# A change to a kernel

A Trainium2 kernel in Tile for eight cores. Each change is traced through the code before it is run; then its result is given, and at the end why.

## The inputs

From the reference program:

~~~python
D_MODEL = 2048
BATCH = 1
SEQ = 512
DEPTH = 1
D_MIX = D_MODEL
D_CONV = D_MIX // 2
CONV_WIDTH = 3
N_HEADS = 8
HEAD_DIM = 128
D_ATTN = N_HEADS * HEAD_DIM
N_KV_HEADS = 2
GQA_GROUP = N_HEADS // N_KV_HEADS
D_KV = N_KV_HEADS * HEAD_DIM
N_BRANCH = 3
CMP_LEN = 32
CMP_STRIDE = 16
CMP_HIDDEN = 256
SLC_LEN = 64
N_SLC = 16
WINDOW = 512
Q_BLOCK = 128
ROPE_THETA = 10000.0
D_FF = 4 * D_MODEL
EPS = 1e-6
FORCE_BONUS = 1e4
D_IN = 3 * D_CONV + D_ATTN + 2 * N_BRANCH * D_KV + N_BRANCH * N_HEADS
kernel_name = "hybrid_shortconv_nsa_adaln_block"
_drawn_inputs = setup_float32
def setup_float32(seed: int = 0) -> dict:
    key = jax.random.key(0)
    ks = jax.random.split(key, 24)
    f32 = jnp.float32
    def nrm(k, shape, s):
        return jax.random.normal(k, shape, f32) * s
    L = DEPTH
    return {
        "x": nrm(ks[0], (BATCH, SEQ, D_MODEL), 1.0),
        "c": nrm(ks[1], (BATCH, D_MODEL), 1.0),
        "w_ada": nrm(ks[2], (L, D_MODEL, 6 * D_MODEL), 0.5 * D_MODEL ** -0.5),
        "b_ada": nrm(ks[3], (L, 6 * D_MODEL), 0.02),
        "norm1_g": 1.0 + nrm(ks[4], (L, D_MODEL), 0.02),
        "w_in": nrm(ks[5], (L, D_MODEL, D_IN), D_MODEL ** -0.5),
        "conv_w": nrm(ks[6], (L, CONV_WIDTH, D_CONV), CONV_WIDTH ** -0.5),
        "conv_b": nrm(ks[7], (L, D_CONV), 0.02),
        "cmp_pe_k": nrm(ks[8], (L, CMP_LEN, HEAD_DIM), 0.1),
        "cmp_pe_v": nrm(ks[9], (L, CMP_LEN, HEAD_DIM), 0.1),
        "cmp_w1_k": nrm(ks[10], (L, CMP_LEN * HEAD_DIM, CMP_HIDDEN), (CMP_LEN * HEAD_DIM) ** -0.5),
        "cmp_w2_k": nrm(ks[11], (L, CMP_HIDDEN, HEAD_DIM), CMP_HIDDEN ** -0.5),
        "cmp_w1_v": nrm(ks[12], (L, CMP_LEN * HEAD_DIM, CMP_HIDDEN), (CMP_LEN * HEAD_DIM) ** -0.5),
        "cmp_w2_v": nrm(ks[13], (L, CMP_HIDDEN, HEAD_DIM), CMP_HIDDEN ** -0.5),
        "gnorm_conv_g": 1.0 + nrm(ks[14], (L, D_CONV), 0.02),
        "gnorm_attn_g": 1.0 + nrm(ks[15], (L, D_ATTN), 0.02),
        "w_out": nrm(ks[16], (L, D_MIX, D_MODEL), D_MIX ** -0.5),
        "norm2_g": 1.0 + nrm(ks[17], (L, D_MODEL), 0.02),
        "w_ff1": nrm(ks[18], (L, D_MODEL, D_FF), D_MODEL ** -0.5),
        "w_ff2": nrm(ks[19], (L, D_FF, D_MODEL), D_FF ** -0.5),
        "normf_g": 1.0 + nrm(ks[20], (D_MODEL,), 0.02),
    }
def setup_float32(seed=0):
    import zlib
    import numpy as np
    out = dict(_drawn_inputs(seed))
    spreads = {}
    factors = {'norm1_g': 7.133,
     'conv_b': 191.53,
     'cmp_pe_k': 8.0,
     'cmp_pe_v': 13.234,
     'gnorm_conv_g': 112.316,
     'gnorm_attn_g': 109.901,
     'norm2_g': 18.091,
     'normf_g': 24.011}
    for name, (base, spread) in spreads.items():
        noise = np.random.default_rng([zlib.crc32(name.encode()), seed]).standard_normal(out[name].shape)
        drawn = base * np.exp(spread * noise) if base else spread * noise
        out[name] = __import__('jax').numpy.asarray(drawn.astype(out[name].dtype))
    for name, factor in factors.items():
        out[name] = (out[name] * factor).astype(out[name].dtype)
    return out
def setup_inputs():
    return {k: jnp.asarray(v).astype(jnp.bfloat16) for k, v in setup_float32(0).items()}
~~~

## The kernel

This version passes the check below. Parts that the changes do not touch are left out, as marked.

~~~python
import numpy as np
import ml_dtypes
import concourse.bass as bass
from concourse import mybir
BF = mybir.dt.bfloat16
F32 = mybir.dt.float32
FP = mybir.dt.float16
ALU = mybir.AluOpType
ACT = mybir.ActivationFunctionType
AX = mybir.AxisListType
EPS = 1e-6
ALL = [list(range(8))]
EIGHT = ("core_a", "core_b", "hbm")
def input_shard_spec():
    return {
        "norm1_g": (None, EIGHT),
        "norm2_g": (None, EIGHT),
        "conv_w": (None, None, EIGHT),
        "conv_b": (None, EIGHT),
        "gnorm_conv_g": (None, EIGHT),
        "gnorm_attn_g": (None, EIGHT),
        "normf_g": (EIGHT,),
# ... lines 23 to 47 left out
def kernel(tc, ins, outs):
    nc = tc.nc
    V, S, G, P, SP = nc.vector, nc.scalar, nc.gpsimd, nc.tensor, nc.sync
    out = outs[0]
    ET = mybir.EngineType
# ... lines 53 to 65 left out
    def spd(after=None, **kw):
        d = SP.dma_start(**kw)
        prev = after or (last[-1] if last else None)
        if prev is not None:
            tc.add_manual_dep(
                d.ins, prev.ins.name,
                mybir.DependencyInfo(mybir.DependencyClass.NoSync, mybir.DependencyReason.SCHED_ONLY),
                reason="issue order",
            )
        last.append(d)
        return d
    def wload(o, i, depth=3):
        ins_ = spd(out=o, in_=i)
        if len(chain) >= depth:
            tc.add_manual_dep(
                ins_.ins,
                chain[-depth].ins.name,
                mybir.DependencyInfo(mybir.DependencyClass.Sync, mybir.DependencyReason.DATA),
                reason="dma depth",
            )
        chain.append(ins_)
        return ins_
    def hold(load, until):
        tc.add_manual_dep(
            load.ins, until.ins.name,
            mybir.DependencyInfo(mybir.DependencyClass.Sync, mybir.DependencyReason.DATA),
            reason="exchange first",
        )
    pending = []
    def fill(ns):
        t = 0
        while pending and t < ns:
            try:
                t += next(pending[0])
            except StopIteration:
                pending.pop(0)
    def drain(gen):
        if gen in pending:
            while pending[0] is not gen:
                fill(1)
            while pending and pending[0] is gen:
                fill(1)
# ... lines 108 to 111 left out
    ):
        def ps(tag, shape, dt=F32):
            n = {"mm": 2, "s": 3, "t": 2, "o": 1}[tag]
            return PS.tile(shape, dt, tag=tag, bufs=n, name="ps_" + tag)
        ident = K.tile([128, 128], BF, name="ident")
        idf = K.tile([128, 128], F32, name="idf")
        cc = K.tile([128, 2], F32, name="cc")
        mhalf = K.tile([128, 4], F32, name="mhalf")
        ones = K.tile([128, 1], BF, name="ones")
        wff1 = K.tile([128, 16, 1024], BF, name="wff1")
        vec = K.tile([128, 40], F32, name="vec")
        xo = K.tile([128, 4, 256], BF, name="xo")
        g12 = K.tile([128, 2, 256], BF, name="g12")
        nfB = K.tile([128, 256], F32, name="nfB")
        m2 = K.tile([128, 4], F32, name="m2")
        e1 = K.tile([128, 8, 4], F32, name="e1")
        hb = K.tile([128, 4 * 8 * 259], BF, name="hb")
        hT = hb[:, 0:8192].bitcast(FP).rearrange("p (k t) -> p k t", k=16)
        h2T = hb[:].rearrange("p (c r f) -> p c r f", c=4, r=8)
        h2p = [K.tile([128, 259], BF, name=f"h2p{c}") for c in range(4)]
        x1b = [K.tile([128, 256], BF, name=f"x1b{c}") for c in range(4)]
        sc = K.tile([128, 16], FP, name="sc")
        jk2 = K.tile([128, 256], BF, name="jk2")
# ... lines 135 to 138 left out
        def rsq(o, ss, scale, tmp):
            V.tensor_scalar(out=tmp, in0=ss, scalar1=scale, scalar2=EPS, op0=ALU.mult, op1=ALU.add)
            G.tensor_tensor(out=o, in0=tmp, in1=mhalf[:, 0 : o.shape[-1]], op=ALU.pow)
        with tc.sbuf_pool(name="early", bufs=1) as E, tc.sbuf_pool(name="wk", bufs=2) as W:
            tab = E.tile([128, 1280], FP, name="tab")
            msk = E.tile([128, 256], BF, name="msk")
# ... lines 145 to 148 left out
            ycA = E.tile([128, 8, 516], BF, name="ycA")
            yaA = [E.tile([128, 8, 129], BF, name=f"yaA{c}") for c in range(4)]
            wgA = E.tile([128, 8, 48], BF, name="wgA")
            kvA = E.tile([128, 8, 512], FP, name="kvA")
            hidA = E.tile([128, 8, 62], F32, name="hidA")
            xnA = E.tile([128, 2, 8, 512], FP, tag="b16", bufs=2, name="xnA")
# ... lines 155 to 162 left out
            def ag(o, i, pat="R p f -> S p R f", a2a=False):
                s = sem.pop(0)
                kw = dict(rearrange=pat) if a2a else dict(repeat=pat)
                inc = cc1.remote_dma_broadcast_einops(o, i, remote_sem=s, **kw)
                cc1.wait_inc(s, inc, acquire=[o])
            crow = E.tile([16, 128], BF, name="crow")
            rows1 = E.tile([14, 128], BF, name="rows1")
            rowsP = E.tile([16, 128], BF, name="rowsP")
            rows3 = E.tile([10, 128], BF, name="rows3")
            ada1 = E.tile([128, 16, 2, 256], BF, tag="b16", bufs=2, name="ada")
            xs = E.tile([128, 2, 512], BF, name="xs")
            xnS = E.tile([128, 2, 512], FP, name="xnS")
            pairF = E.tile([128, 128], F32, name="pairF")
            asrc = ins["w_ada"][0, :, :].rearrange("(k p) (j m) -> p k j m", p=128, j=6)
            S.dma_start(out=ident[:], in_=d_msk[:, 256:384])
            S.dma_start(out=crow[:], in_=ins["c"][0, :].rearrange("(k p) -> k p", p=128))
            warm = E.tile([128, 4], F32, name="warm")
            S.activation(warm[:], mhalf[:], ACT.Tanh)
            S.dma_start(out=rows1[12:14, :], in_=ins["norm1_g"][0, :].rearrange("(k p) -> k p", p=128))
            bsrc = ins["b_ada"][0, :].rearrange("(j s h m) -> h s j m", j=6, s=8, h=2)
            for h in range(2):
                S.dma_start(out=rows1[6 * h : 6 * h + 6, :], in_=bsrc[h, bass.ds(pidA, 1), :, :])
            spd(out=tab[:], in_=d_tab[:, :])
            pidS = SP.partition_id()
            for h in range(2):
                spd(
                    out=xs[64 * h : 64 * h + 64, :, :],
                    in_=ins["x"][0, bass.ds(pidS * 64, 64), :].rearrange("t (q h c) -> h t q c", q=2, h=2)[h],
                )
            def ada_load(t, js):
                for kh in range(2):
                    for n, j in js:
                        wload(
                            t[:, 8 * kh : 8 * kh + 8, n, :],
                            asrc[:, 8 * kh : 8 * kh + 8, j, bass.ds(pidS * 256, 256)],
                        )
            ada_load(ada1, [(0, 0), (1, 1)])
            wgp = E.tile([128, 2, 24], BF, name="wgp")
            spd(
                out=wgp[:],
                in_=ins["w_in"][0, bass.ds(pidS * 256, 256), 5632:5656].rearrange("(h p) n -> p h n", p=128),
            )
            wsrc = ins["w_in"][0, :, :].rearrange("(k p) n -> p k n", p=128)
            wkv = E.tile([128, 16, 256], BF, tag="w8", bufs=2, name="wkv")
            fsel = pidS // 2 + pidS // 5 + pidS // 7
            wkv_ = []
            for kh in range(2):
                wkv_ += [None]
                wkv_[kh] = wload(wkv[:, 8 * kh : 8 * kh + 8, :], wsrc[:, 8 * kh : 8 * kh + 8, bass.ds(4096 + fsel * 256, 256)])
            spd(out=cc[:], in_=d_cc[bass.ds(pidS, 1), :, :].rearrange("o p f -> (o p) f"))
            wqc = [E.tile([128, 16, 128], BF, tag="wqc", bufs=4, name=f"wqc{n}") for n in range(4)]
            wload(wqc[0][:], wsrc[:, :, bass.ds(3072 + pidS * 128, 128)])
            isk = (pidS // 2) % 2 == 0
            isv = (pidS // 2) % 2 == 1
            cond_a = {}
            def needs(inst, key):
                for d in cond_a[key]:
                    tc.add_manual_dep(
                        inst.ins, d.ins.name,
                        mybir.DependencyInfo(mybir.DependencyClass.Sync, mybir.DependencyReason.DATA),
                        reason="loaded under a condition",
                    )
            def either(key, out_, k_, v_):
                a_ = spd(out=out_, in_=k_, cond=isk)
                b_ = spd(after=last[-2], out=out_, in_=v_, cond=isv)
                cond_a.setdefault(key, []).append(a_)
                tc.declare_no_dep(b_.ins, a_.ins, reason="only one of the two runs")
            spd(out=msk[:], in_=d_msk[:, 0:256])
            either("pe", rowsP[:], ins["cmp_pe_k"][0, :, :], ins["cmp_pe_v"][0, :, :])
            cw1 = E.tile([128, 16, 256], BF, tag="w8", bufs=2, name="cw1")
            for kh in range(2):
                either(
                    "cw1",
                    cw1[:, 8 * kh : 8 * kh + 8, :],
                    *[
                        ins[nm][0, :, :].rearrange("(l p) n -> p l n", p=128)[:, 8 * kh : 8 * kh + 8, :]
                        for nm in ("cmp_w1_k", "cmp_w1_v")
                    ],
                )
            spd(out=rows3[0:2, :], in_=ins["norm2_g"][0, :].rearrange("(k p) -> k p", p=128))
            spd(out=rows3[2:5, :], in_=ins["conv_w"][0, :, :])
            spd(out=rows3[5:6, :], in_=ins["conv_b"][:, :])
            spd(out=rows3[6:7, :], in_=ins["gnorm_conv_g"][:, :])
            spd(out=rows3[7:8, :], in_=ins["gnorm_attn_g"][:, :])
            spd(out=rows3[8:10, :], in_=ins["normf_g"][:].rearrange("(k p) -> k p", p=128))
            wb_ = []
            for n, off in ((1, 1024), (2, 2048)):
                for kh in range(2):
                    wb_ += [None]
                    wb_[-1] = wload(
                        wqc[n][:, 8 * kh : 8 * kh + 8, :],
                        wsrc[:, 8 * kh : 8 * kh + 8, bass.ds(off + pidS * 128, 128)],
                    )
            for kh in range(2):
                wload(wqc[3][:, 8 * kh : 8 * kh + 8, :], wsrc[:, 8 * kh : 8 * kh + 8, bass.ds(pidS * 128, 128)])
            cw2 = E.tile([128, 2, 2, 128], BF, name="cw2")
            for n, nm in enumerate(("cmp_w2_k", "cmp_w2_v")):
                spd(out=cw2[:, n, :, :], in_=ins[nm][0, :, :].rearrange("(t p) n -> p t n", p=128))
            ada2 = E.tile([128, 16, 1, 256], BF, tag="b16", bufs=2, name="ada2")
            ada_load(ada2, [(0, 2)])
            wout = E.tile([128, 16, 256], BF, tag="w8", bufs=2, name="wout")
            wosrc = ins["w_out"][0, :, :].rearrange("(k p) n -> p k n", p=128)
            for kh in (1, 0):
                wload(wout[:, 8 * kh : 8 * kh + 8, :], wosrc[:, 8 * kh : 8 * kh + 8, :])
            spd(
                out=xo[:], in_=ins["x"][0, :, bass.ds(pidS * 256, 256)].rearrange("(c p) m -> p c m", p=128)
            )
            ada3 = E.tile([128, 16, 2, 256], BF, tag="b16", bufs=2, name="ada3")
            ada_load(ada3, [(0, 3), (1, 4)])
            wff1_ = []
            f1src = ins["w_ff1"][0, :, :].rearrange("(k p) n -> p k n", p=128)
            for mp in range(4):
                for kh in range(2):
                    wff1_ += [None]
                    wff1_[-1] = wload(
                        wff1[:, 8 * kh : 8 * kh + 8, 256 * mp : 256 * mp + 256],
                        f1src[:, 8 * kh : 8 * kh + 8, 256 * mp : 256 * mp + 256],
                        depth=1 if mp < 2 else 2,
                    )
            def b_of(j):
                return vec[:, j : j + 7 : 6]
            def gemv(t, pg, ns=(0, 1)):
                for kt in range(16):
                    for n in ns:
                        for h in range(2):
                            P.matmul(
                                pg[:, 2 * (n - ns[0]) + h : 2 * (n - ns[0]) + h + 1],
                                lhsT=t[:, kt, n, h * 128 : (h + 1) * 128], rhs=sc[:, kt : kt + 1],
                                start=(kt == 0 and n == ns[0] and h == 0),
                                stop=(kt == 15 and n == ns[-1] and h == 1),
                            )
                            yield 33
            def steps(g, n=1000):
                for _ in range(n):
                    if next(g, None) is None:
                        return
            jk = E.tile([128, 2, 512], BF, tag="jkz", name="jk")
            sab = E.tile([128, 2], F32, name="sab")
            rr = E.tile([128, 1], F32, name="rr")
            tmp1 = E.tile([128, 1], F32, name="tmp1")
# ... lines 303 to 306 left out
            def modulate(kt):
# ... lines 308 to 311 left out
                if kt % 4 == 3:
                    S.activation(
                        dst, src, ACT.Identity, bias=e1[:, R, 2 + h : 3 + h], scale=e1[:, R, h : h + 1]
                    )
                else:
                    V.tensor_scalar(
                        out=dst, in0=src, scalar1=e1[:, R, h : h + 1],
                        scalar2=e1[:, R, 2 + h : 3 + h], op0=ALU.mult, op1=ALU.add,
                    )
            pc = ps("t", [128, 16], BF)
            P.transpose(pc[:], crow[:], ident[0:16, 0:16])
            cT = E.tile([128, 16], F32, name="cT")
            V.tensor_copy(cT[:], pc[:])
            th = E.tile([128, 16], F32, name="th")
            S.activation(th[:], cT[:], ACT.Tanh, scale=0.5)
            V.tensor_scalar(out=th[:], in0=th[:], scalar1=0.5, scalar2=0.5, op0=ALU.mult, op1=ALU.add)
            V.tensor_tensor(out=sc[:], in0=th[:], in1=cT[:], op=ALU.mult)
            S.activation(jk[:, 0, :], xs[:, 0, :], ACT.Square, accum_out=sab[:, 0:1])
# ... lines 330 to 337 left out
            dg = E.tile([128, 128], FP, name="dg")
# ... lines 339 to 351 left out
            e1p = E.tile([128, 4], F32, name="e1p")
            t1 = E.tile([128, 2], F32, name="t1")
            ge1 = gemv(ada1, pg)
            steps(ge1, 32)
            steps(ge1)
            V.tensor_tensor(out=e1p[:, 2:4], in0=pg[:, 0:2], in1=b_of(0), op=ALU.add)
            V.tensor_tensor(out=t1[:], in0=pg[:, 2:4], in1=b_of(1), op=ALU.add)
            e1done = V.scalar_tensor_tensor(
                out=e1p[:, 0:2], in0=t1[:], scalar=1.0, in1=vec[:, 12:14], op0=ALU.add, op1=ALU.mult
            )
            hold(wkv_[1], e1done)
            ag(e1[:], e1p[:])
            ag(xnA[:, 1, :, :], xnS[:, 1, :])
# ... lines 365 to 371 left out
            ckv = E.tile([128, 512], FP, tag="c1", name="ckv")
            skv = E.tile([128, 512], FP, tag="c2", name="skv")
            V.tensor_scalar(out=ckv[:], in0=cosT, scalar1=cc[:, 0:1], scalar2=cc[:, 1:2], op0=ALU.mult, op1=ALU.add)
            V.tensor_scalar(out=skv[:], in0=sinT, scalar1=cc[:, 0:1], scalar2=None, op0=ALU.mult)
            def projg(w, pm, k0=0, k1=16):
                for kt in range(k0, k1):
                    P.matmul(pm[:], lhsT=w(kt), rhs=hT[:, kt, :], start=(kt == 0), stop=(kt == 15))
                    yield 263
            def rope1(pm, scale):
                u = W.tile([128, 512], FP, name="u")
                S.activation(u[:], pm[:], ACT.Copy, scale=scale)
                return u
            def rope2(u, co, si, dst):
                pr = ps("t", [128, 512])
                P.matmul(pr[:], lhsT=rotM, rhs=u[:], start=True, stop=True)
                a = W.tile([128, 512], FP, bufs=1, name="ra")
                b = W.tile([128, 512], FP, bufs=1, name="rb")
                V.tensor_tensor(out=a[:], in0=u[:], in1=co, op=ALU.mult)
                V.tensor_tensor(out=b[:], in0=pr[:], in1=si, op=ALU.mult)
                return V.tensor_tensor(out=dst, in0=a[:], in1=b[:], op=ALU.add)
            kvS = E.tile([128, 8, 512], FP, name="kvS")
# ... lines 393 to 410 left out
            wg = E.tile([128, 16, 3], BF, name="wg")
# ... lines 412 to 415 left out
            Gt = E.tile([128, 2, 2, 32], FP, name="Gt")
            G.memset(Gt[:], 0.0)
            kvc = E.tile([128, 3, 512], FP, name="kvc")
# ... lines 419 to 425 left out
            def vec2():
                pv3 = ps("t", [128, 10], BF)
                P.transpose(pv3[:], rows3[:], ident[0:10, 0:10])
                V.tensor_copy(vec[:, 14:24], pv3[:])
# ... lines 430 to 436 left out
            qT = E.tile([128, 512], FP, name="qT")
            rope2(uq, cosT, sinT, qT[:])
            gate = E.tile([128, 4, 3], F32, name="gate")
            S.activation(gate[:], pgt[:], ACT.Tanh, scale=0.5)
            V.tensor_scalar(out=gate[:], in0=gate[:], scalar1=0.5, scalar2=0.5, op0=ALU.mult, op1=ALU.add)
            vm = E.tile([128, 1], F32, name="vm")
            V.tensor_scalar(out=vm[:], in0=cmpb[:, 0, 0:1], scalar1=0.0, scalar2=None, op0=ALU.is_ge)
            V.tensor_tensor(out=gate[:, 0, 0:1], in0=gate[:, 0, 0:1], in1=vm[:], op=ALU.mult)
            hidS = E.tile([128, 8, 62], F32, name="hidS")
            phs = []
            for t in range(2):
                ph = ps("t", [128, 93])
                for l in range(16):
# ... lines 450 to 453 left out
                    )
                    if t == 0 and l == 0:
                        needs(mm, "cw1")
                phs.append(ph)
                pec = E.tile([128, 1], F32, name=f"pec{t}")
                V.tensor_copy(pec[:], ph[:, 62:63])
                for g in range(2):
                    V.tensor_scalar(
                        out=hidS[:, 4 * g : 4 * g + 4, 31 * t : 31 * t + 31],
                        in0=ph[:, 31 * g : 31 * g + 31].unsqueeze(1).to_broadcast([128, 4, 31]),
                        scalar1=pec[:], scalar2=None, op0=ALU.add,
                    )
            ag(hidA[:], hidS[:], "R p S f -> S p R f", a2a=True)
            ycp = E.tile([128, 516], BF, name="ycp")
            cv = {}
            def conv():
                pm = ps("mm", [128, 512])
                yield from projg(lambda kt: wqc[1][:, kt, :], pm)
                cv["uc"] = E.tile([128, 512], BF, tag="c1", name="ucs")
                S.copy(cv["uc"][:], pm[:])
                pm = ps("mm", [128, 512])
                yield from projg(lambda kt: wqc[2][:, kt, :], pm)
                cv["h"] = pm
                pm = ps("mm", [128, 512])
                yield from projg(lambda kt: wqc[3][:, kt, :], pm)
                cv["b"] = pm
            def conv1():
                vpad = E.tile([128, 514], BF, tag="c2", name="vpad")
                G.memset(vpad[:, 0:2], 0.0)
                V.tensor_tensor(out=vpad[:, 2:514], in0=cv["h"][:], in1=cv["uc"][:], op=ALU.mult)
                z = E.tile([128, 512], F32, tag="jkz", name="z")
                S.activation(z[:], vpad[:, 2:514], ACT.Identity, bias=vec[:, 19:20], scale=vec[:, 18:19])
                cv["z"], cv["v"] = z, vpad
            def conv2():
                z, vpad = cv["z"], cv["v"]
                for k in (1, 0):
                    V.scalar_tensor_tensor(
                        out=z[:], in0=vpad[:, k : k + 512], scalar=vec[:, 16 + k : 17 + k], in1=z[:],
                        op0=ALU.mult, op1=ALU.add,
                    )
            def conv3():
                z = cv["z"]
                V.tensor_tensor(out=z[:], in0=cv["b"][:], in1=z[:], op=ALU.mult)
                ysq = E.tile([128, 512], BF, tag="c1", name="ysq")
                S.activation(ysq[:], z[:], ACT.Square)
                V.tensor_scalar(out=ycp[:, 0:512], in0=z[:], scalar1=vec[:, 20:21], scalar2=None, op0=ALU.mult)
                conv.ysq = ysq
            def conv_end():
                pq = ps("t", [128, 4])
                for c in range(4):
                    P.matmul(
                        pq[:, c : c + 1], lhsT=conv.ysq[:, c * 128 : (c + 1) * 128], rhs=ones[:],
                        start=True, stop=True,
                    )
                hold(wff1_[0], V.tensor_copy(ycp[:, 512:516], pq[:]))
                ag(ycA[:], ycp[:])
            gcol = E.tile([128, 6], FP, name="gcol")
            def mod_g(n, tag):
                pg = ps(tag, [128, 2])
                yield from gemv(ada2, pg, (n,))
                V.tensor_tensor(
                    out=gcol[:, 2 * n : 2 * n + 2], in0=pg[:], in1=b_of(2 if n == 0 else 5), op=ALU.add
                )
            def bcast(n, dst):
                pb = ps("t", [128, 256])
                for h in range(2):
                    P.matmul(
                        pb[:, h * 128 : (h + 1) * 128],
                        lhsT=gcol[:, 2 * n + h : 2 * n + h + 1].to_broadcast([128, 128]), rhs=identF,
                        start=True, stop=True,
                    )
                S.copy(dst, pb[:])
            def fold1(kh):
                V.tensor_tensor(
                    out=wout[:, 4 * kh : 4 * kh + 4, :], in0=wout[:, 4 * kh : 4 * kh + 4, :],
                    in1=g12[:, 0:1, :].to_broadcast([128, 4, 256]), op=ALU.mult,
                )
            def mod_n2():
                pg = ps("t", [128, 4])
                yield from gemv(ada3, pg)
                V.tensor_tensor(out=m2[:, 2:4], in0=pg[:, 0:2], in1=b_of(3), op=ALU.add)
                t2 = E.tile([128, 2], F32, name="t2")
                V.tensor_tensor(out=t2[:], in0=pg[:, 2:4], in1=b_of(4), op=ALU.add)
                V.scalar_tensor_tensor(
                    out=m2[:, 0:2], in0=t2[:], scalar=1.0, in1=vec[:, 14:16], op0=ALU.add, op1=ALU.mult
                )
                S.copy(h2p[0][:, 128:258:129], m2[:, 2:4])
            g_conv, g_g1, g_n2 = conv(), mod_g(0, "o"), mod_n2()
            pending += [g_conv]
            kcT = E.tile([128, 32], FP, name="kcT")
            vcm = E.tile([32, 128], FP, name="vcm")
            def gelu():
                hx = E.tile([128, 2, 62], F32, name="hx")
                ha = E.tile([128, 2, 62], F32, name="ha")
                V.tensor_tensor(out=hx[:], in0=hidA[:, 0:4:2, :], in1=hidA[:, 1:4:2, :], op=ALU.add)
                V.tensor_tensor(out=ha[:], in0=hx[:], in1=hx[:], op=ALU.mult)
                V.scalar_tensor_tensor(
                    out=ha[:], in0=ha[:], scalar=1.0 / 0.044715, in1=hx[:], op0=ALU.add, op1=ALU.mult
                )
                S.activation(ha[:], ha[:], ACT.Tanh, scale=0.7978845608028654 * 0.044715)
                return hx, ha
            def gelu2(hx, ha):
                V.scalar_tensor_tensor(
                    out=Gt[:, :, :, 0:31], in0=ha[:].rearrange("p k (t j) -> p k t j", t=2), scalar=1.0,
                    in1=hx[:].rearrange("p k (t j) -> p k t j", t=2), op0=ALU.add, op1=ALU.mult,
                )
            def cmp2():
                pk = ps("t", [128, 2, 128])
                for t in range(2):
                    P.matmul(
                        pk[:, 0, 0:32], lhsT=cw2[:, 0, t, :], rhs=Gt[:, 0, t, :], start=(t == 0), stop=(t == 1)
                    )
                for t in range(2):
                    P.matmul(
                        pk[0:32, 1, :], lhsT=Gt[:, 1, t, :], rhs=cw2[:, 1, t, :], start=(t == 0), stop=(t == 1)
                    )
                S.activation(kcT[:], pk[:, 0, 0:32], ACT.Copy, scale=0.5)
                S.activation(vcm[:], pk[0:32, 1, :], ACT.Copy, scale=0.5)
            kT = {1: kvA[:, 4, :], 2: kvA[:, 6, :]}
            vN = {}
            for b, sl in ((1, 5), (2, 7)):
                vN[b] = E.tile([128, 4, 128], FP, name=f"vN{b}")
            def vtrans():
                for b, sl in ((1, 5), (2, 7)):
                    pt = ps("t", [128, 4, 128], FP)
                    for kb in range(4):
                        P.transpose(pt[:, kb, :], kvA[:, sl, kb * 128 : (kb + 1) * 128], identF)
                    S.copy(vN[b][:], pt[:])
            st = [dict() for _ in range(4)]
            ptc = E.tile([32, 4, 128], BF, name="ptc")
            def a_s(c):
                n = (c + 1) * 128
                d = st[c]
                qc = qT[:, c * 128 : (c + 1) * 128]
                d["nm"] = W.tile([128, 2], F32, name="nm")
                d["rs"] = W.tile([128, 2], F32, name="rs")
                d["p"] = {}
                for b in (1, 2):
                    sp = ps("s", [128, n])
                    if n > 128:
                        P.matmul(sp[:, 0 : n - 128], lhsT=qc, rhs=kT[b][:, 0 : n - 128], start=True, stop=True)
                    P.matmul(sp[:, n - 128 : n], lhsT=qc, rhs=kT[b][:, n - 128 : n], start=True, stop=False)
                    P.matmul(sp[:, n - 128 : n], lhsT=ident[:], rhs=causal, start=False, stop=True)
                    V.tensor_reduce(out=d["nm"][:, b - 1 : b], in_=sp[:], axis=AX.X, op=ALU.max, negate=True)
                    pb = W.tile([128, n], BF, tag=f"pb{b}", name=f"pb{b}")
                    S.activation(
                        pb[:], sp[:], ACT.Exp, bias=d["nm"][:, b - 1 : b], accum_out=d["rs"][:, b - 1 : b]
                    )
                    d["p"][b] = pb
            def a_d(c):
                d = st[c]
                V.reciprocal(d["rs"][:], d["rs"][:])
                V.tensor_tensor(out=d["rs"][:], in0=d["rs"][:], in1=gate[:, c, 1:3], op=ALU.mult)
                d["dg"] = {}
                for b in (1, 2):
                    dg = W.tile([128, 128], BF, tag="dgw", bufs=4, name="dgw")
                    V.tensor_scalar(
                        out=dg[:], in0=ident[:], scalar1=d["rs"][:, b - 1 : b], scalar2=None, op0=ALU.mult
                    )
                    d["dg"][b] = dg
            def a_t(c):
                d = st[c]
                d["pt"] = {}
                for b in (1, 2):
                    pt = ps("t", [128, (c + 1) * 128])
                    for kb in range(c + 1):
                        P.matmul(
                            pt[:, kb * 128 : (kb + 1) * 128], lhsT=d["p"][b][:, kb * 128 : (kb + 1) * 128],
                            rhs=d["dg"][b][:], start=True, stop=True,
                        )
                    pts = E.tile([128, (c + 1) * 128], BF, name=f"pts{c}{b}")
                    if b == 1:
                        V.tensor_copy(pts[:], pt[:])
                    else:
                        S.copy(pts[:], pt[:])
                    d["pt"][b] = pts
            cm = {}
            def x_s():
# ... lines 632 to 637 left out
                nm = E.tile([128, 4], F32, name="nmc")
                rs = E.tile([128, 4], F32, name="rsc")
                V.tensor_reduce(out=nm[:], in_=sp[:], axis=AX.X, op=ALU.max, negate=True)
                pc_ = E.tile([128, 4, 32], BF, name="pcmp")
# ... lines 642 to 646 left out
            def x_d():
                rs = cm["rs"]
                V.reciprocal(rs[:], rs[:])
                V.tensor_tensor(out=rs[:], in0=rs[:], in1=gate[:, :, 0], op=ALU.mult)
                cm["dg"] = []
                for c in range(4):
                    dg = W.tile([128, 128], BF, tag="dgc", bufs=4, name="dgc")
                    V.tensor_scalar(out=dg[:], in0=ident[:], scalar1=rs[:, c : c + 1], scalar2=None, op0=ALU.mult)
                    cm["dg"].append(dg)
            def x_t():
                pt = ps("t", [32, 4, 128])
                for c in range(4):
                    P.matmul(pt[:, c, :], lhsT=cm["p"][:, c, :], rhs=cm["dg"][c][:], start=True, stop=True)
                S.copy(ptc[:], pt[:])
            def a_o(c):
                d = st[c]
                po = ps("s", [128, 128])
                P.matmul(po[:], lhsT=vcm[:], rhs=ptc[:, c, :], start=True, stop=False)
                for b in (1, 2):
                    for kb in range(c + 1):
                        P.matmul(
                            po[:], lhsT=vN[b][:, kb, :], rhs=d["pt"][b][:, kb * 128 : (kb + 1) * 128],
                            start=False, stop=(b == 2 and kb == c),
                        )
                d["yap"] = W.tile([128, 129], BF, bufs=4, name="yap")
                d["sq"] = W.tile([128, 128], BF, bufs=4, name="sq")
                S.activation(d["sq"][:], po[:], ACT.Square)
                S.activation(d["yap"][:, 0:128], po[:], ACT.Copy, scale=vec[:, 21:22])
            def a_q(c):
                d = st[c]
                pq = ps("o", [128, 1])
                P.matmul(pq[:], lhsT=d["sq"][:], rhs=ones[:], start=True, stop=True)
                V.tensor_copy(d["yap"][:, 128:129], pq[:])
                ag(yaA[c][:], d["yap"][:])
            fill(500)
            vtrans()
            a_s(0)
            fill(1800)
            a_s(1)
            vec2()
            fill(1600)
            a_d(0)
            a_t(0)
            ge = gelu()
            fill(1600)
            a_d(1)
            gelu2(*ge)
            a_s(2)
            fill(1300)
            a_t(1)
            cmp2()
            fill(1300)
            conv1()
            x_s()
            a_d(2)
            fill(1300)
            conv2()
            a_t(2)
            x_d()
            fill(1300)
            x_t()
            a_s(3)
            steps(g_g1)
            drain(g_conv)
            conv3()
            a_o(0)
            bcast(0, g12[:, 0, :])
            a_o(1)
            conv_end()
            a_q(0)
            a_d(3)
            a_o(2)
            a_q(1)
            for kh in (2, 3):
                fold1(kh)
            a_t(3)
            a_q(2)
            steps(g_n2)
            a_o(3)
            V.tensor_copy(gcol[:, 4:6], vec[:, 22:24])
            a_q(3)
            bcast(2, nfB[:])
            for kh in (0, 1):
                fold1(kh)
            rc = E.tile([128, 4], F32, name="rc")
            sc4 = E.tile([128, 4], F32, name="sc4")
            tc4 = E.tile([128, 4], F32, name="tc4")
            def r2_of(hf):
                s2 = K.tile([128, 2], F32, name=f"s2{hf}")
                r2 = K.tile([128, 2], F32, name=f"r2{hf}")
                V.tensor_reduce(
                    out=s2[:], in_=h2T[:, 2 * hf : 2 * hf + 2, :, 258], axis=AX.X, op=ALU.add
                )
                rsq(r2[:], s2[:], 1.0 / 2048, s2[:])
                return r2
            def o_a(c):
                pw = ps("mm" if c < 2 else "s", [128, 2, 256])
                for R in range(8):
                    P.matmul(
                        pw[:, 0, :], lhsT=yaA[c][:, R, 0:128], rhs=wout[:, 8 + R, :],
                        start=(R == 0), stop=(R == 7),
                    )
                st[c]["pw"] = pw
            def o_u(c):
                u1 = W.tile([128, 256], F32, bufs=4, name="u1")
                V.scalar_tensor_tensor(
                    out=u1[:], in0=st[c]["pw"][:, 0, :], scalar=ra[:, c : c + 1], in1=xo[:, c, :],
                    op0=ALU.mult, op1=ALU.add,
                )
                st[c]["u1"] = u1
            def o_c(c):
                d = st[c]
                pw, u1 = d["pw"], d["u1"]
                for R in range(8):
                    P.matmul(
                        pw[:, 1, :], lhsT=ycA[:, R, c * 128 : (c + 1) * 128], rhs=wout[:, R, :],
                        start=(R == 0), stop=(R == 7),
                    )
                V.scalar_tensor_tensor(
                    out=x1b[c][:], in0=pw[:, 1, :], scalar=rc[:, c : c + 1], in1=u1[:], op0=ALU.mult, op1=ALU.add
                )
                with nc.allow_low_precision(reason="partial sum of squares travels as bf16"):
                    S.activation(jk2[:], x1b[c][:], ACT.Square, accum_out=h2p[c][:, 258:259])
            def o_t(c):
                px = ps("t", [128, 2, 128], BF)
                for h in range(2):
                    P.transpose(px[:, h, :], x1b[c][:, h * 128 : (h + 1) * 128], ident[:])
                V.tensor_scalar(
                    out=h2p[c][:, 0:128], in0=px[:, 0, :], scalar1=m2[:, 0:1], scalar2=None, op0=ALU.mult,
                )
                d_ = V.tensor_scalar(
                    out=h2p[c][:, 129:257], in0=px[:, 1, :], scalar1=m2[:, 1:2], scalar2=None, op0=ALU.mult,
                )
                if c == 3:
                    hold(wff1_[4], d_)
                ag(h2T[:, c, :, :], h2p[c][:])
            ra = E.tile([128, 4], F32, name="ra1")
            sa4 = E.tile([128, 4], F32, name="sa4")
            ta4 = E.tile([128, 4], F32, name="ta4")
            def ra_of(c):
                V.tensor_reduce(
                    out=sa4[:, c : c + 1], in_=yaA[c][:, :, 128:129].rearrange("p r c -> p c r"),
                    axis=AX.X, op=ALU.add,
                )
                rsq(ra[:, c : c + 1], sa4[:, c : c + 1], 1.0 / 1024, ta4[:, c : c + 1])
# ... lines 792 to 795 left out
            V.tensor_reduce(
                out=sc4[:], in_=ycA[:, :, 512:516].rearrange("p r c -> p c r"), axis=AX.X, op=ALU.add
            )
            rsq(rc[:], sc4[:], 1.0 / 1024, tc4[:])
            o_u(0)
            o_u(1)
            ra_of(2)
            ra_of(3)
            o_c(0)
            o_a(2)
            o_t(0)
            o_c(1)
            o_u(2)
            o_a(3)
            o_t(1)
            o_c(2)
            o_u(3)
            o_c(3)
            o_t(2)
            r2a = r2_of(0)
            o_t(3)
            ctx1.__exit__(None, None, None)
        with tc.sbuf_pool(name="late", bufs=1) as L, tc.sbuf_pool(name="wk2", bufs=2) as W:
            ada4 = L.tile([128, 16, 1, 256], BF, name="ada4")
            ada_load(ada4, [(0, 5)])
            wff2 = L.tile([128, 64, 256], BF, name="wff2")
            f2src = ins["w_ff2"][0, :, :].rearrange("(k p) n -> p k n", p=128)
            for q in range(8):
                wload(wff2[:, 8 * q : 8 * q + 8, :], f2src[:, 8 * q : 8 * q + 8, :])
            g2c = L.tile([128, 2], F32, name="g2c")
            aT = [L.tile([128, 8, 8, 256], BF, name=f"aT{h}") for h in range(2)]
            fA = [L.tile([128, 8, 257], BF, name=f"fA{c}") for c in range(4)]
            r2B = L.tile([128, 4, 128], F32, name="r2B")
            shw = L.tile([128, 8], F32, name="shw")
            with tc.collective(
                replica_groups=ALL, shared_outs=[t[:] for t in aT] + [t[:] for t in fA], sems=12
            ) as cc1:
                sem = list(cc1.sems)
                def ag2(o, i, pat):
                    s = sem.pop(0)
                    inc = cc1.remote_dma_broadcast_einops(o, i, remote_sem=s, repeat=pat)
                    cc1.wait_inc(s, inc, acquire=[o])
                def r2_bc(hf, r2):
                    pr = ps("t", [128, 2, 128])
                    for c in range(2):
                        P.matmul(
                            pr[:, c, :], lhsT=r2[:, c : c + 1].to_broadcast([128, 128]), rhs=idf[:],
                            start=True, stop=True,
                        )
                    S.copy(r2B[:, 2 * hf : 2 * hf + 2, :], pr[:])
                def f1(hf, m):
                    w = 129 if hf == 0 else 128
                    pf = ps("mm", [128, 2, w])
                    for kt in range(16):
                        R, h = kt // 2, kt % 2
                        P.matmul(
                            pf[:], lhsT=wff1[:, kt, m * 128 : (m + 1) * 128],
                            rhs=h2T[:, 2 * hf : 2 * hf + 2, R, 129 * h : 129 * h + w],
                            start=(kt == 0), stop=(kt == 15),
                        )
                    return pf
                def f1e(hf, m, pf, dst):
                    if hf == 0:
                        V.tensor_copy(shw[:, m : m + 1], pf[:, 0, 128:129])
                    t = W.tile([128, 2, 128], F32, name="t")
                    V.tensor_tensor(
                        out=t[:], in0=pf[:, :, 0:128], in1=r2B[:, 2 * hf : 2 * hf + 2, :], op=ALU.mult
                    )
                    rl = W.tile([128, 256], F32, name="rl")
                    S.activation(rl[:], t[:].rearrange("p a b -> p (a b)"), ACT.Relu, bias=shw[:, m : m + 1])
                    V.tensor_tensor(out=dst, in0=rl[:], in1=rl[:], op=ALU.mult)
                fold = iter(range(16))
                def fold2():
                    q = next(fold, None)
                    if q is not None:
                        V.tensor_tensor(
                            out=wff2[:, 4 * q : 4 * q + 4, :], in0=wff2[:, 4 * q : 4 * q + 4, :],
                            in1=g12[:, 1:2, :].to_broadcast([128, 4, 256]), op=ALU.mult,
                        )
                def g2_bc():
                    pg = ps("t", [128, 2])
                    steps(gemv(ada4, pg, (0,)))
                    V.tensor_tensor(out=g2c[:], in0=pg[:], in1=b_of(5), op=ALU.add)
                    pb = ps("t", [128, 256])
                    for h in range(2):
                        P.matmul(
                            pb[:, h * 128 : (h + 1) * 128],
                            lhsT=g2c[:, h : h + 1].to_broadcast([128, 128]), rhs=idf[:],
                            start=True, stop=True,
                        )
                    S.copy(g12[:, 1, :], pb[:])
                for hf in range(2):
                    for mp in range(4):
                        if hf == 1 and mp == 0:
                            g2_bc()
                        ap_ = W.tile([128, 2, 256], BF, tag="ap", bufs=3, name="ap")
                        if hf == 0 and mp == 1:
                            r2b = r2_of(1)
                        for m in range(2):
                            pf = f1(hf, 2 * mp + m)
                            if hf == 0 and mp == 0 and m == 0:
                                r2_bc(0, r2a)
                            if hf == 0 and mp == 3 and m == 0:
                                r2_bc(1, r2b)
                            f1e(hf, 2 * mp + m, pf, ap_[:, m, :])
                            if hf == 1:
                                fold2()
                                fold2()
                        ag2(
                            aT[hf][:, :, 2 * mp : 2 * mp + 2, :].rearrange("p r m t -> p r (m t)"),
                            ap_[:].rearrange("p m t -> p (m t)"), "R p f -> S p R f",
                        )
                for c in range(4):
                    hf, off = c // 2, (c % 2) * 128
                    pf = ps("mm", [128, 256])
                    for R in range(8):
                        for m in range(8):
                            P.matmul(
                                pf[:], lhsT=aT[hf][:, R, m, off : off + 128], rhs=wff2[:, 8 * R + m, :],
                                start=(R + m == 0), stop=(R + m == 14),
                            )
                    tt = W.tile([128, 256], F32, name="tt")
                    V.tensor_tensor(out=tt[:], in0=pf[:], in1=x1b[c][:], op=ALU.add)
                    fp = W.tile([128, 257], BF, name="fp")
                    jk3 = W.tile([128, 256], BF, name="jk3")
                    with nc.allow_low_precision(reason="partial sum of squares travels as bf16"):
                        S.activation(jk3[:], tt[:], ACT.Square, accum_out=fp[:, 256:257])
                    V.tensor_tensor(out=fp[:, 0:256], in0=tt[:], in1=nfB[:], op=ALU.mult)
                    ag2(fA[c][:], fp[:], "R p f -> S p R f")
                    sf = W.tile([128, 1], F32, name="sf")
                    rf = W.tile([128, 1], F32, name="rf")
                    V.tensor_reduce(
                        out=sf[:], in_=fA[c][:, :, 256:257].rearrange("p r c -> p c r"),
                        axis=AX.X, op=ALU.add,
                    )
                    rsq(rf[:], sf[:], 1.0 / 2048, sf[:])
                    for q in range(2):
                        fo = W.tile([128, 4, 256], BF, bufs=4, name="fo")
# ... lines 934 to 942 left out
~~~

## The check

Each version is built for the chip and then run in the instruction-level simulator with its race detector on. The run must end, and the outputs must be finite and agree with the reference within bounds. A version can fail by a data race, a semaphore race, a deadlock, NaN or inf, wrong values, a read of memory that it has not written, or a refusal by the build. The simulator fills memory that was never written with NaN and refuses most reads of bytes that still belong to an earlier tile. Tile gives a tile its slot at its first write; tiles of one tag take their slots in the order in which the code first writes them, while other ready work may be reordered; a deadlock over slots is found when the kernel is built.

## Change 1, to the kernel above

~~~diff
--- before.py
+++ after.py
@@ -245,6 +245,16 @@
             spd(out=rows3[6:7, :], in_=ins["gnorm_conv_g"][:, :])
             spd(out=rows3[7:8, :], in_=ins["gnorm_attn_g"][:, :])
             spd(out=rows3[8:10, :], in_=ins["normf_g"][:].rearrange("(k p) -> k p", p=128))
+            f1src = ins["w_ff1"][0, :, :].rearrange("(k p) n -> p k n", p=128)
+            wff1_ = []
+            def f1load(mp, depth):
+                for kh in range(2):
+                    wff1_.append(wload(
+                        wff1[:, 8 * kh : 8 * kh + 8, 256 * mp : 256 * mp + 256],
+                        f1src[:, 8 * kh : 8 * kh + 8, 256 * mp : 256 * mp + 256],
+                        depth=depth,
+                    ))
+            f1load(0, 3)
             wb_ = []
             for n, off in ((1, 1024), (2, 2048)):
                 for kh in range(2):
@@ -269,16 +279,9 @@
             )
             ada3 = E.tile([128, 16, 2, 256], BF, tag="b16", bufs=2, name="ada3")
             ada_load(ada3, [(0, 3), (1, 4)])
-            wff1_ = []
-            f1src = ins["w_ff1"][0, :, :].rearrange("(k p) n -> p k n", p=128)
-            for mp in range(4):
-                for kh in range(2):
-                    wff1_ += [None]
-                    wff1_[-1] = wload(
-                        wff1[:, 8 * kh : 8 * kh + 8, 256 * mp : 256 * mp + 256],
-                        f1src[:, 8 * kh : 8 * kh + 8, 256 * mp : 256 * mp + 256],
-                        depth=1 if mp < 2 else 2,
-                    )
+            f1load(1, 1)
+            f1load(2, 1)
+            f1load(3, 2)
             def b_of(j):
                 return vec[:, j : j + 7 : 6]
             def gemv(t, pg, ns=(0, 1)):
@@ -505,7 +508,7 @@
                         pq[:, c : c + 1], lhsT=conv.ysq[:, c * 128 : (c + 1) * 128], rhs=ones[:],
                         start=True, stop=True,
                     )
-                hold(wff1_[0], V.tensor_copy(ycp[:, 512:516], pq[:]))
+                hold(wff1_[2], V.tensor_copy(ycp[:, 512:516], pq[:]))
                 ag(ycA[:], ycp[:])
             gcol = E.tile([128, 6], FP, name="gcol")
             def mod_g(n, tag):
@@ -702,24 +705,24 @@
             fill(1300)
             conv2()
             a_t(2)
+            fill(1300)
             x_d()
-            fill(1300)
+            drain(g_conv)
+            conv3()
             x_t()
             a_s(3)
+            conv_end()
+            a_o(0)
             steps(g_g1)
-            drain(g_conv)
-            conv3()
-            a_o(0)
-            bcast(0, g12[:, 0, :])
             a_o(1)
-            conv_end()
             a_q(0)
             a_d(3)
+            bcast(0, g12[:, 0, :])
             a_o(2)
             a_q(1)
+            a_t(3)
             for kh in (2, 3):
                 fold1(kh)
-            a_t(3)
             a_q(2)
             steps(g_n2)
             a_o(3)
@@ -778,7 +781,7 @@
                     out=h2p[c][:, 129:257], in0=px[:, 1, :], scalar1=m2[:, 1:2], scalar2=None, op0=ALU.mult,
                 )
                 if c == 3:
-                    hold(wff1_[4], d_)
+                    hold(wff1_[6], d_)
                 ag(h2T[:, c, :, :], h2p[c][:])
             ra = E.tile([128, 4], F32, name="ra1")
             sa4 = E.tile([128, 4], F32, name="sa4")
@@ -804,24 +807,24 @@
             o_c(0)
             o_a(2)
             o_t(0)
+            o_u(2)
             o_c(1)
-            o_u(2)
             o_a(3)
             o_t(1)
+            o_u(3)
             o_c(2)
-            o_u(3)
             o_c(3)
             o_t(2)
             r2a = r2_of(0)
             o_t(3)
             ctx1.__exit__(None, None, None)
         with tc.sbuf_pool(name="late", bufs=1) as L, tc.sbuf_pool(name="wk2", bufs=2) as W:
-            ada4 = L.tile([128, 16, 1, 256], BF, name="ada4")
-            ada_load(ada4, [(0, 5)])
             wff2 = L.tile([128, 64, 256], BF, name="wff2")
             f2src = ins["w_ff2"][0, :, :].rearrange("(k p) n -> p k n", p=128)
             for q in range(8):
                 wload(wff2[:, 8 * q : 8 * q + 8, :], f2src[:, 8 * q : 8 * q + 8, :])
+            ada4 = L.tile([128, 16, 1, 256], BF, name="ada4")
+            ada_load(ada4, [(0, 5)])
             g2c = L.tile([128, 2], F32, name="g2c")
             aT = [L.tile([128, 8, 8, 256], BF, name=f"aT{h}") for h in range(2)]
             fA = [L.tile([128, 8, 257], BF, name=f"fA{c}") for c in range(4)]
@@ -864,14 +867,6 @@
                     rl = W.tile([128, 256], F32, name="rl")
                     S.activation(rl[:], t[:].rearrange("p a b -> p (a b)"), ACT.Relu, bias=shw[:, m : m + 1])
                     V.tensor_tensor(out=dst, in0=rl[:], in1=rl[:], op=ALU.mult)
-                fold = iter(range(16))
-                def fold2():
-                    q = next(fold, None)
-                    if q is not None:
-                        V.tensor_tensor(
-                            out=wff2[:, 4 * q : 4 * q + 4, :], in0=wff2[:, 4 * q : 4 * q + 4, :],
-                            in1=g12[:, 1:2, :].to_broadcast([128, 4, 256]), op=ALU.mult,
-                        )
                 def g2_bc():
                     pg = ps("t", [128, 2])
                     steps(gemv(ada4, pg, (0,)))
@@ -886,8 +881,6 @@
                     S.copy(g12[:, 1, :], pb[:])
                 for hf in range(2):
                     for mp in range(4):
-                        if hf == 1 and mp == 0:
-                            g2_bc()
                         ap_ = W.tile([128, 2, 256], BF, tag="ap", bufs=3, name="ap")
                         if hf == 0 and mp == 1:
                             r2b = r2_of(1)
@@ -898,9 +891,6 @@
                             if hf == 0 and mp == 3 and m == 0:
                                 r2_bc(1, r2b)
                             f1e(hf, 2 * mp + m, pf, ap_[:, m, :])
-                            if hf == 1:
-                                fold2()
-                                fold2()
                         ag2(
                             aT[hf][:, :, 2 * mp : 2 * mp + 2, :].rearrange("p r m t -> p r (m t)"),
                             ap_[:].rearrange("p m t -> p (m t)"), "R p f -> S p R f",
@@ -908,6 +898,8 @@
                 for c in range(4):
                     hf, off = c // 2, (c % 2) * 128
                     pf = ps("mm", [128, 256])
+                    if c == 1:
+                        g2_bc()
                     for R in range(8):
                         for m in range(8):
                             P.matmul(
@@ -915,7 +907,8 @@
                                 start=(R + m == 0), stop=(R + m == 14),
                             )
                     tt = W.tile([128, 256], F32, name="tt")
-                    V.tensor_tensor(out=tt[:], in0=pf[:], in1=x1b[c][:], op=ALU.add)
+                    V.tensor_tensor(out=tt[:], in0=pf[:], in1=g12[:, 1, :], op=ALU.mult)
+                    V.tensor_tensor(out=tt[:], in0=tt[:], in1=x1b[c][:], op=ALU.add)
                     fp = W.tile([128, 257], BF, name="fp")
                     jk3 = W.tile([128, 256], BF, name="jk3")
                     with nc.allow_low_precision(reason="partial sum of squares travels as bf16"):
~~~

### Trace

1. The hunks in order, without judgement.
- `f1load(0, 3)` moves the mp=0 part of `wff1` ahead of `wb_`. `f1load(1, 1)`, `f1load(2, 1)` and `f1load(3, 2)` stay after `ada3`. This touches the SP queue, `chain` and `wff1_`.
- `conv_end` holds `wff1_[2]` instead of `[0]`.
- The attention schedule reorders `x_d`, `drain`, `conv3`, `conv_end`, `g_g1`, `bcast(0)`, `a_t(3)` and the folds. PSUM tags `t`, `s` and `o` are touched, along with `gcol` and `g12[:, 0]`.
- `o_t(3)` holds `wff1_[6]` instead of `[4]`.
- `o_u(2)` and `o_u(3)` each move one place earlier.
- `wff2` loads come before `ada4`.
- `fold2` is removed, with its calls.
- `g2_bc()` moves from hf=1, mp=0 to the output loop at `c == 1`.
- `tt` becomes `pf * g12[:, 1, :]`, then `+ x1b[c]`.

2. Do the loads still cover `wff1` once each? The calls use mp=0, 1, 2, 3, each with kh=0, 1. That makes eight entries, with columns `256 * mp` and rows `8 * kh`. Index 2 is mp=1, kh=0, and index 6 is mp=3, kh=0. `wff1` is a K tile of its own, so the early load waits on no slot. At the first call `chain` already holds more than three loads, so `chain[-3]` exists. Every slice of `wff1` is covered once.

3. Can the holds close a cycle on SP? `wff1_[2]` waits for the `ycp` copy. Behind it in SP issue order are, of the printed loads, only later `wff1` parts and the late loads. `conv_end` needs `wqc[1..3]` and `vec`, whose loads are issued earlier. `wff1_[6]` waits for `d_` of `o_t(3)`, which needs `wout`, `xo` and `m2`. `m2` comes from `ada3`, issued before `wff1_[2]`. Neither hold waits on something queued behind it.

4. Does `conv()` reach its keys in time? Its matmuls count 263 each. The fills before `conv1` are 500, 1800, 1600, 1600, 1300 and 1300, giving 2+7+7+7+5+5 = 33 `next` calls. The 33rd resumes after the second projection's 16th matmul and sets `cv["h"]`, so `conv1` finds it. Two more fills make 43. `drain(g_conv)` runs the last five and the end, setting `cv["b"]` before `conv3`. The new place of `drain` is sound.

5. Tags in the reordered section:
- `ysq` takes `c1` after `ucs`, whose last read is in `conv1`.
- `conv_end` takes a `t` slot whose reader is the following `V.tensor_copy`. `x_t` takes a `t` slot read by `S.copy(ptc[:], pt[:])`.
- `a_s(3)` takes two `s` tiles, each read by its reduction and exponential. `po` of `a_o(0)` is read by `S.activation`.
- `mod_g` takes the single `o` bank, and the `gcol` add frees it before `a_q(0)` wants it.

No first write of a tag waits on a later-written reader.

6. Does `bcast(0)` still follow its source, and the folds follow it? `steps(g_g1)` writes `gcol[:, 0:2]` ahead of `bcast(0, g12[:, 0, :])`, and the first `fold1(kh)` comes later. The `ag` calls keep the order `conv_end`, then `a_q(0)`, so semaphores are popped in the same order. Both orders hold.

7. `o_u(2)` before `o_c(1)`: it reads `st[2]["pw"][:, 0, :]`, written by `o_a(2)` above, and `ra` from `ra_of(2)`. `o_u(3)` follows `o_a(3)`. `u1` has four slots for four chunks. In `pw`, `o_c` clears bits over the bank with `start`. The Trainium skill's PSUM page says such a clear leaves data alone, and group 0 is already complete. No loss results.

8. The late loads: the tile sizes in `late` are the same, so the swap adds no bytes. `ada4` is loaded before `g2_bc` reads it through the dependency on its tile. The algebra is also consistent: scaling the columns of `wff2` by g2 equals scaling `pf` by `g12[:, 1, :]`. In the new multiply one input is PSUM and one is SBUF, which the PSUM page allows for VectorE.

9. Who writes `g12[:, 1, :]` before its first read? The printed writers of `g12` are `bcast(0, g12[:, 0, :])`, which fills half 0, and `S.copy(g12[:, 1, :], pb[:])` inside `g2_bc`. `bcast(2, nfB[:])` goes elsewhere. `mod_g` is created only as `mod_g(0, "o")`.

10. Running the output loop by hand:
- c=0: `pf` takes an `mm` slot, `if c == 1` is false, and 64 matmuls run. Then `V.tensor_tensor(out=tt[:], in0=pf[:], in1=g12[:, 1, :], op=ALU.mult)` reads half 1.
- c=1: `g2_bc()` runs and writes half 1, then the multiply reads it.
- c=2 and c=3 read the written half.

So the first trip reads 256 bf16 columns on 128 partitions that nothing printed has written.

11. Could scheduling put the write first? Dependencies follow the order in which the code accesses a tile. The c=0 read precedes the c=1 `S.copy`, so the copy must wait for the read as a write after read. No schedule reverses it. In the code before, `g2_bc` ran at hf=1, mp=0, ahead of every fold; the removal took that ordering away.

12. Could another line fill half 1? `g12` is its own K tile with one tag, and lines 135 to 138 are left out; they are not guessed at. What would follow if nothing stopped the read: `tt` is computed from the unwritten fill, so the square's accumulator and `fp` for chunk 0 carry it, and `ag2` spreads it to `fA[0]` and the output rows 0 to 127.

13. Ranking: steps 2 to 8 closed. The one standing fault is the c=0 read of `g12[:, 1, :]`, and it falls on every schedule. The forecast is a read of never-written memory.

Verdict before the run: it reads memory that it has not written, or goes out of bounds (chance of passing: 3 in 100).

### Result

The version read memory that it had not written, or went out of bounds.

~~~text
concourse.bass_interp.WorkerFailure: Worker process crashed during simulation: 1 (exit code 1), 3 (exit code 1), 4 (exit code 1), 7 (exit code 1)
Worker 1 raised RuntimeError: Attempt to read data for sbuf tensor g12_114 (id: 14) accessed memory that's uninitialized
(The other workers' errors are in this exception's `raised`, and on stderr.)
~~~

## Trying a fix

Steps 9 and 10 found it: the uninitialized `g12_114` is `g12`, whose half 1 is read at c=0 while the guard `if c == 1` delays `g2_bc()`. The first trip must call it; no other printed read precedes its writer.

~~~diff
--- before.py
+++ after.py
@@ -899,5 +899,5 @@
                     hf, off = c // 2, (c % 2) * 128
                     pf = ps("mm", [128, 256])
-                    if c == 1:
+                    if c == 0:
                         g2_bc()
                     for R in range(8):
~~~

`g2_bc()` now writes `g12[:, 1, :]` before the c=0 multiply reads it, and all four chunks use that copy. Its two `t` tiles each have a printed reader, and `pf` sits in an `mm` bank that no matmul has opened yet. The `ada4` load waits for nothing that the output loop produces. The remaining risk is a race or a wrong value in the reordered attention part that the crash hid; steps 2 to 8 make that small. Chance of passing: 90 in 100.

The patched version passed the check.

The run confirms the cure in the simulator, and no chip ran it. The rest of the change stays, though no run tested its hunks alone. One part of the change is given up: in the code, the matmuls of `g2_bc()`, which wait for the `ada4` load, now stand ahead of chunk 0's 64 matmuls. "The first trip must call it" is too strong: a call ahead of the loop also writes half 1 in time.

## Why change 1 failed

The deciding rule is that Tile takes dependencies from the order in which the code accesses a tile, so a write traced after a read can only wait for that read. Before the change `g2_bc()` stood under `if hf == 1 and mp == 0:`, ahead of both `fold2()` calls, which were the only printed readers of half 1.

A chip would be harmed by the code's own order: chunk 0 would be scaled by whatever bytes lay in that half, squared into `fp[:, 256:257]` and sent to all cores, giving wrong output rows 0 to 127. Not run.

The trace in hindsight. The forecast was right, and by the real cause. Steps 9, 10 and 11 decide the case, and they hold.

Recounted: eight `wff1` loads; fills of 2+7+7+7+5+5 = 33 `next` calls, the 33rd setting `cv["h"]`; 43 after two more fills, leaving five and the end to `drain`; `u1` with four slots.

The result settles the question in step 12, whether a left-out line might fill half 1: none did in time. The message names `g12` without the half, and the patch, which only moves the write of half 1 ahead of the c=0 read, passed. The stop ended the run there, but the patched version passed with the new load order, holds and attention order, which steps 2 to 8 closed.

To carry over. When a change moves a producer call or its consumer, find the first read in the order of the code and the write of that exact slice ahead of it. Where the read stands in a loop and the producer is under a condition on the trip, run the first trip by hand.
